# A change to a kernel

A Trainium2 kernel in raw Bass. Each change is traced through the code before it is run; then its result is given, and at the end why.

## The inputs

From the reference program:

~~~python
D_MODEL = 1024
BATCH = 1
SEQ = 512
DEPTH = 2
CHUNK = 64
N_META = 16
N_A = DEPTH // 2
N_B = DEPTH - N_A
D_FF = 2816
POOL_WINDOWS = (2, 4, 8, 16)
N_POOL_GROUPS = len(POOL_WINDOWS)
POOL_GROUP = D_MODEL // N_POOL_GROUPS
N_HEADS = 8
QK_NOPE = 64
QK_ROPE = 32
V_HEAD = 64
KV_RANK = 256
Q_RANK = 384
ROPE_THETA = 10000.0
Q_BLOCK = 128
EPS = 1e-6
DEPTH_2 = 1
HEAD_DIM = 64
W_ATTN = N_HEADS * HEAD_DIM
C_CONF = D_MODEL // 2
CONF_WIDTH = 31
C_SC = D_MODEL // 2
SC_WIDTH = 3
N_BRANCH = 3
D_FF_2 = ((8 * D_MODEL + 2) // 3 + 255) // 256 * 256
BLOCK_Q = 128
SPLIT_SIZES = (W_ATTN, W_ATTN, W_ATTN, C_CONF, C_CONF, C_SC, C_SC, C_SC, N_BRANCH * D_MODEL)
SPLIT_IDX = tuple(int(i) for i in np.cumsum(SPLIT_SIZES)[:-1])
N_IN = int(sum(SPLIT_SIZES))
_drawn_inputs = setup_inputs
def setup_inputs(seed=0):
    out = dict(first_inputs(seed))
    for name, value in second_inputs(seed + 1).items():
        if name != "x":
            out[name + "_2"] = value
    return out
def setup_inputs(seed=0):
    import zlib
    import numpy as np
    out = dict(_drawn_inputs(seed))
    spreads = {}
    factors = {'kv_in_norm': 3.573,
     'kv_latent_norm': 3.584,
     'q_latent_norm': 4.994,
     'q_norm_g_2': 7.58,
     'k_norm_g_2': 7.648,
     'conf_dw_b_2': 5.107,
     'conf_ln_g_2': 3.375,
     'conf_ln_b_2': 8.0,
     'gate_b_2': 8.0}
    for name, (base, spread) in spreads.items():
        noise = np.random.default_rng([zlib.crc32(name.encode()), seed]).standard_normal(out[name].shape)
        drawn = base * np.exp(spread * noise) if base else spread * noise
        out[name] = __import__('jax').numpy.asarray(drawn.astype(out[name].dtype))
    for name, factor in factors.items():
        out[name] = (out[name] * factor).astype(out[name].dtype)
    return out
~~~

## The kernel

This version passes the check below. Parts that the changes do not touch are left out, as marked.

~~~python
from contextlib import ExitStack
import numpy as np
import concourse.bass as bass
from concourse import mybir
F32 = mybir.dt.float32
F32R = mybir.dt.float32r
ALU = mybir.AluOpType
ACT = mybir.ActivationFunctionType
AX_X = mybir.AxisListType.X
P = 128
D = 1024
KD = D // P
SEQ = 512
NT = SEQ // P
NMETA = 16
T1 = SEQ + NMETA
HALF = T1 // 2
CUT = SEQ // 2
# ... lines 19 to 22 left out
KP = KD // 2
# ... lines 24 to 26 left out
RKV, RQ = 256, 384
KKV, KQ = RKV // P, RQ // P
# ... lines 29 to 32 left out
CW = 512
CT = CW // P
CONV, SCW = 31, 3
BRANCHES = (0, 2, 1)
RING = 5
RAW = 6
UW = 1024
SLOTS = 4
WARM = 13
BANK = 512
NEG = -1.0e30
# ... lines 44 to 51 stand in the diff
GAIN = {}
for _n, _k in (("ffn1_norm", 16), ("mix_norm", 16), ("ffn2_norm", 16), ("pool_scale", 8),
# ... lines 54 to 61 left out
        self.value, self.slot, self.known = {}, {}, False
# ... lines 63 to 71 left out
    def at(self, eng, name):
        return self.value[eng, name] if self.known else 1
# ... lines 74 to 95 left out
        for part, pairs in enumerate(PAIRS):
# ... lines 97 to 163 left out
LAST_BANKS = {("V", NH - 2, 0): 7, ("T", NH - 1, 2): 4, ("T", NH - 1, 3): 5, ("V", NH - 1, 0): 3}
# ... lines 165 to 194 left out
    after = {"z": 3, "r": 1, "o": 1}
    order = [quarters.pop(0)]
    for hd in range(NH):
        for what, n in after.items():
# ... lines 199 to 202 left out
def program(nc, w, out, C):
    C.start()
    at = C.at
    ctx = ExitStack()
    with ctx:
        def sem(name):
            return ctx.enter_context(nc.semaphore(name))
        top = [nc.sbuf_base if not callable(nc.sbuf_base) else nc.sbuf_base()]
        limit = nc.sbuf_usable_end if not callable(nc.sbuf_usable_end) else nc.sbuf_usable_end()
        def place(name, shape, dt=F32, at=None):
            size = int(np.prod(shape[1:])) * 4
            size = (size + 31) // 32 * 32
            if at is None:
                at = top[0]
                top[0] += size
                assert top[0] <= limit, (name, top[0], limit)
            return nc.alloc_sbuf_tensor_at(name, list(shape), dt, offset=at)
# ... lines 220 to 224 left out
        top[0] = (top[0] + 31) // 32 * 32
        raw = place("raw", [P, RAW, UW])
        wH = place("wH", [P, RING, UW], F32R)
        wS_at = top[0]
        wL = place("wL", [P, RING, UW], F32R)
        wS = place("wS", [P, RING, UW], F32, wS_at)
# ... lines 231 to 236 stand in the diff
        spH_at = top[0]
        rl = place("rl", [P, T1])
        hbn_at = top[0]
        var = place("var", [P, T1])
        ss = place("ss", [P, T1])
        sd = place("sd", [P, T1])
        z1 = top[0]
        t1 = place("t1", [P, 2, T1])
# ... lines 245 to 250 stand in the diff
        xbytes = {T: 7 * KP * XROW[T] * 4 for T in (T1, SEQ)}
# ... lines 252 to 349 left out
        ps = ctx.enter_context(nc.psum_tensor("ps", [P, 2 * SLOTS, BANK], F32))
# ... lines 351 to 357 stand in the diff
            return ap.rearrange("p (c n) -> p c n", c=2)
# ... lines 359 to 361 left out
        def halves(s, T):
            return ps[:, 2 * s:2 * s + 2, 0:T // 2]
        def scores(hd, i):
            b = C.slot.get(f"mla:S{hd}:{i}", 0)
            w = NMETA + (i + 1) * P
            return ps[:, b:b + (w + BANK - 1) // BANK, :].rearrange("p b n -> p (b n)")[:, 0:w]
        def flat(s):
# ... lines 369 to 374 stand in the diff
            if name.endswith("norm1"):
# ... lines 376 to 382 left out
        dve_done = sem("dve_done")
        act_done = sem("act_done")
        s_x = [sem(f"x_in{k}") for k in range(0, KD, 2)]
        s_c = sem("consts_in")
# ... lines 387 to 403 left out
        def _(sp):
# ... lines 405 to 494 left out
            for c, name in enumerate(("h:f4out:half", f"h:f4out:{KD - 1}")):
                half = slice(c * SEQ // 2, (c + 1) * SEQ // 2)
                sp.wait_ge(dve_done, at("dve", name))
# ... lines 498 to 513 left out
        def _(pe):
            owner = [None] * SLOTS
            count = [0]
            def done(ins, name):
                ins.then_inc(pe_done, 1)
                C.tick("pe", name)
            def free(s):
                if owner[s]:
                    eng, ev = owner[s]
                    pe.wait_ge({"dve": dve_done, "act": act_done}[eng], at(eng, ev))
            def ahead(n):
                return TURN[(count[0] + n) % SLOTS]
            def group(name, reader=None, s=None):
                if s is None:
                    s = ahead(0)
                    count[0] += 1
                free(s)
# ... lines 531 to 545 stand in the diff
                if UNITS[u].raw is None or u in BY_DVE:
                    pe.wait_ge(dve_done, at("dve", f"low:{u}"))
# ... lines 548 to 559 left out
            def stats(name, s, src, lhs, ev):
                pe.wait_ge(dve_done, at("dve", ev))
                for n, ap in enumerate(src):
                    T = ap.shape[1]
                    cuts = [(0, CUT), (CUT, T1)] if T == T1 else [(0, T)]
                    for c, (a, b) in enumerate(cuts):
                        to = CUT if T == T1 and c == 0 else 0
                        ins = nc.tensor.matmul(ps[:, 2 * s + c, to:to + b - a], lhs, ap[:, a:b],
# ... lines 568 to 581 stand in the diff
                TH = T // 2
                bH, bL = blocks[f]
# ... lines 584 to 595 left out
                for p, only in runs:
# ... lines 597 to 600 left out
                    for j, k in ([(j, k) for k in range(KP) for j in range(2)] if p == "g1" else
# ... lines 602 to 604 left out
                        if what == "g" and j == 0:
                            pe.wait_ge(dve_done, at("dve", f"xp:f{f}:{4 * e + k}"))
                        s = slots[what][j]
# ... lines 608 to 613 stand in the diff
                                                       stop=e == 1 and k == KP - 1 and q == 2,
                                                       skip_group_check=True)
# ... lines 616 to 619 left out
            def ffn(f):
                T = ftok(f)
                TH = T // 2
                bH, bL = blocks[f]
                aH, aL = hidden[f]
                turn = 0
                for part, n in enumerate(PAIRS):
                    st = f"gu{f}{part}"
                    for it in range(n):
# ... lines 629 to 634 left out
                        for i, p in enumerate(turns(part, it)):
# ... lines 636 to 642 left out
                            elif p == 6:
                                s = x
                                pe.wait_ge(act_done, at("act", f"{st}:{it}:c1"))
                            elif p == 3:
                                s = y
                                pe.wait_ge(act_done, at("act", f"{st}:{it}:c5"))
                            elif p == 7:
                                s = x
                                pe.wait_ge(act_done, at("act", f"{st}:{it}:c6"))
                            else:
                                s = x
                            for j in range(2):
                                if p == 4:
                                    pe.wait_ge(dve_done, at("dve", f"{st}:{it}:u22{j}"))
                                for k in range(KP):
                                    if part == 0 and it == 1 and j == 0 and p in (4, 5, 6, 7):
                                        pe.wait_ge(dve_done, at("dve", f"x{p}:f{f}:{k}"))
                                    c = k * 2 * P + j * P
                                    wh, wl = (t[:, (u + i) % RING, c:c + P] for t in (wH, wL))
# ... lines 662 to 672 stand in the diff
                    st = f"dn{f}{part}"
                    u = U0[st]
                    order = (3 - x, 1, 2, x)
                    for dg in range(2):
                        sl = []
                        for js in down_steps(n, dg, part):
                            for j in js:
                                weights(u + dg * n + j)
                            for d in range(4):
                                if js[0] == 0:
                                    sl.append(group(f"{st}:{4 * dg + d}", None, order[d]))
                                if f == 4 and part == len(PAIRS) - 1 and dg and d == 3:
# ... lines 685 to 694 left out
                                    continue
                                for fl in range(2 * js[0], 2 * js[-1] + 2):
# ... lines 697 to 709 stand in the diff
                                done(ins, f"{st}:u{dg * n + js[-1]}")
# ... lines 711 to 716 left out
            sl = {}
            def maps(t, gs):
                if t not in sl:
                    sl[t] = group(f"zt:{t}", ("act", f"zt:{t}"))
                for g in gs:
                    for a in range(2):
                        k = 2 * g + a
                        if t == 0:
                            pe.wait_ge(dve_done, at("dve", f"xl:pool:{k}"))
# ... lines 726 to 739 left out
            pe.wait_ge(dve_done, at("dve", f"ss:pool:{KD - 1}"))
# ... lines 741 to 749 left out
            for d in range(KD):
                s = group(f"pool:{d}")
                band = bands[:, d // 2, :]
                for t, (o, end) in enumerate(zout):
                    if d == 0:
                        pe.wait_ge(act_done, at("act", f"zt:{t}"))
                    b0 = (P if t else 0) + o - ztok[t].start
                    for lo, hi in ((o, min(end, CUT)), (max(o, CUT), end)):
                        if lo < hi:
                            bank, b = (0, CUT + lo) if lo < CUT else (1, lo - CUT)
# ... lines 760 to 763 left out
            sl = [group(f"dkv:{d}", ("act", f"clat{d}") if d < KKV else None) for d in range(3)]
            for j in range(4):
                weights(U0["dkv"] + j)
                for d in range(3):
                    for a in range(2):
                        k = 2 * j + a
                        if d == 0:
                            pe.wait_ge(dve_done, at("dve", f"xl:dkv:{k}"))
                        ins = product(sl[d], T1, a * (RKV + P) + d * P, (U0["dkv"] + j) % RING, (xH0[:, k, :], xL0[:, k, :]),
                                      k == 0, k == KD - 1)
                    if j == 3:
# ... lines 775 to 781 stand in the diff
                weights(U0["dq"] + j)
                for k in range(KD):
                    if j == 0:
                        pe.wait_ge(dve_done, at("dve", f"xl:dq:{k}"))
# ... lines 786 to 790 left out
            for d in range(4):
                s = group(f"uk:{d}", ("act", f"kplain{2 * d + 1}"))
                for k in range(KKV):
                    if d == 0:
                        pe.wait_ge(dve_done, at("dve", f"cnl:{k}"))
# ... lines 796 to 909 left out
            def quarter(u, stage, n, e, f, kwait=None, ks=range(4)):
# ... lines 911 to 915 left out
                for k in ks:
                    if kwait and f == 0:
                        pe.wait_ge(dve_done, at("dve", f"xl:{kwait}:{4 * e + k}"))
# ... lines 919 to 933 left out
            def head_stats(n):
                for f in range(2 * n, 2 * n + 2):
                    pe.wait_ge(dve_done, at("dve", f"sql:qk:{f}"))
                    for e, part in enumerate((sqH, sqL)):
                        ins = nc.tensor.matmul(ps[0:2 * NH, 1, :], maskR[:, 0, f * 2 * NH:(f + 1) * 2 * NH],
                                               part[:, f % 2, :], start=f == e == 0, stop=f == NH - 1 and e == 1,
                                               skip_group_check=True)
                    done(ins, f"st:qk:{f}")
            def head_scales(a, b):
                for f in range(a, b):
                    pe.wait_ge(dve_done, at("dve", "hr" if f < 3 else f"qkn{f - 3}"))
                    done(nc.tensor.matmul(ps[:, f % 3 * 2 + 3, :], headsR[0:HROWS, f * P:(f + 1) * P],
                                          hscale[0:HROWS, :], start=True, stop=True), f"hr:{f}")
# ... lines 947 to 955 stand in the diff
                        ins = nc.tensor.matmul(ps[:, 2 * s, t:t + 1], rs[0:1, t * P:(t + 1) * P],
                                               ones[0:1, 0:1], start=t == 0, stop=t == NT - 1,
                                               skip_group_check=True)
                    done(ins, "rcol")
            head_stats(2)
            sl = [group(f"v:{t}") for t in range(NT)]
            for j in range(4):
# ... lines 963 to 977 left out
                if j == 1:
                    pe.wait_ge(act_done, at("act", "heads"))
                if j:
                    head_scales(3 * j - 3, min(3 * j, NH))
            def logits(hd):
                pe.wait_ge(act_done, at("act", f"qpad{hd}"))
                if hd == 0:
                    pe.wait_ge(dve_done, at("dve", f"qkn{NH - 1}"))
                if hd:
                    pe.wait_ge(dve_done, at("dve", f"rd:o2:{hd - 1}"))
# ... lines 988 to 1004 left out
            def values(hd):
                b = ps[:, 2 * NT - 1, :]
                for j in reversed(range(NT)):
                    pe.wait_ge(act_done, at("act", f"a{hd}:{j}"))
# ... lines 1009 to 1023 left out
            for turn, b in enumerate(BRANCHES):
                for p in range(4):
# ... lines 1026 to 1028 left out
                    for e in range(2):
                        s = group(f"y{b}:{2 * p + e}")
                        for k in range(CT):
                            if p == 0 and e == 0:
                                pe.wait_ge(dve_done, at("dve", f"{ready[b]}{k}"))
                            ins = product(s, SEQ, k * 2 * P + e * P, (u + 2) % RING,
                                          (inner[b][0][:, k, :], inner[b][1][:, k, :]),
# ... lines 1036 to 1044 stand in the diff
                sl = [group(f"wo2:{2 * p}"), group(f"wo2:{2 * p + 1}")]
                for e in range(2):
                    weights(u + e)
                    for f in range(2):
                        for k in range(4):
                            if p == 0 and f == 0:
                                pe.wait_ge(dve_done, at("dve", f"mgl{4 * e + k}"))
# ... lines 1052 to 1059 left out
        def _(act):
            def fn(ins, *names):
                ins.then_inc(act_done, 1)
                C.tick("act", *names)
            def on_dve(name):
                act.wait_ge(dve_done, at("dve", name))
# ... lines 1066 to 1068 left out
            def negative(u, name=None):
# ... lines 1070 to 1076 left out
                nc.scalar.activation(wL[:, s, :], raw[:, r % RAW, :], ACT.Copy, scale=-1.0).then_inc(n_done, 1)
            def high(u, name=None):
# ... lines 1079 to 1085 left out
                if r is None:
                    on_dve(f"sum:{u}")
                    nc.scalar.activation(wH[:, s, :], wS[:, s, :], ACT.Copy).then_inc(h_done, 1)
# ... lines 1089 to 1091 left out
                nc.scalar.activation(wH[:, s, :], raw[:, r % RAW, :], ACT.Copy).then_inc(h_done, 1)
            def after(stage, j, name):
# ... lines 1094 to 1099 stand in the diff
                    if k >= 2:
                        on_dve(f"ss:{p}:{k - 2}")
                    fn(nc.scalar.activation(sq[:, k % 2, 0:T], src(p, k), ACT.Square), f"sq:{p}:{k}")
                if gain:
                    fn(nc.scalar.activation((xH0 if T == T1 else xH)[:, k, 0:T], src(p, k), ACT.Copy,
                                            scale=gcol(*gain, k)), f"xh:{p}:{k}")
# ... lines 1106 to 1111 left out
            def plain_block(f, k, gain):
                b = XI[(1, 2)[k // KP]]
                fn(nc.scalar.activation(blocks[f][0][:, b:b + 2, k % KP, :], rows(f, k), ACT.Copy,
                                        scale=gcol(*gain, k)), f"xph:f{f}:{k}")
# ... lines 1116 to 1131 left out
            def prep_blocks(k):
# ... lines 1133 to 1136 left out
                fn(nc.scalar.activation(t2[:, k % 2, 0:SEQ], x2[:, k, :], ACT.Square,
                                        scale=gcol("final_norm", k)), f"sq:final:{k}")
# ... lines 1139 to 1143 left out
            def first_gating(f, gain):
                st, u, T = f"gu{f}0", U0[f"gu{f}0"], ftok(f)
                def silu():
# ... lines 1147 to 1152 stand in the diff
                if f < 2:
                    root(f"f{f}", T)
# ... lines 1155 to 1287 left out
            for k in range(2, KD):
                if k == 6:
                    negative(4)
# ... lines 1291 to 1296 stand in the diff
            fn(nc.scalar.activation(psd, pvar, ACT.Abs_reciprocal_sqrt), "sd:pool")
            on_dve("rs:pool")
            for t in range(NT + 1):
                on_pe(f"zt:{t}")
                fn(nc.scalar.activation(zt[:, t, :], flat(C.slot.get(f"zt:{t}", 0)), ACT.Copy,
                                        scale=prs[:, t:t + 1]), f"zt:{t}")
# ... lines 1303 to 1311 left out
            ffn(1, ("ffn2_norm",), "dkv", ("kv_in_norm",))
# ... lines 1313 to 1318 stand in the diff
                on_pe(f"dkv:{d}")
                fn(nc.scalar.activation(clat[:, d, :], slot(f"dkv:{d}", T1), ACT.Copy), f"clat{d}")
            root("dkv", T1)
            after("dkv", 2, "dkv:u2")
            for k in range(KKV):
                on_dve("ss:dkv:7")
                act.wait_ge(act_done, at("act", f"clat{k}"))
                fn(nc.scalar.activation(sq[:, k, :], clat[:, k, :], ACT.Square), f"sq:kv:{k}")
# ... lines 1327 to 1335 stand in the diff
                fn(nc.scalar.activation(sq[:, k % 2, 0:SEQ], slot(f"dq:{k}", SEQ), ACT.Square), f"sq:cq:{k}")
                fn(nc.scalar.activation(cqH[:, k, 0:SEQ], slot(f"dq:{k}", SEQ), ACT.Copy,
                                        scale=gcol("q_latent_norm", k)), f"cqh:{k}")
# ... lines 1339 to 1359 left out
            for what, hd, i in mla_order() + [("end", 0, 0)]:
# ... lines 1361 to 1387 left out
                elif what == "again":
                    act.wait_ge(act_done, at("act", f"mla:hi{hd}"))
# ... lines 1390 to 1392 left out
            for j in range(4):
                after("wo", j, f"wo:{2 * j + 1}")
                for d in (2 * j, 2 * j + 1):
                    on_dve(f"h:f3:{d}")
                    plain_block(3, d, ("ffn2_norm1",))
# ... lines 1398 to 1404 stand in the diff
                if n == 0:
                    root("final", SEQ)
# ... lines 1407 to 1476 left out
            def layer_norm(p):
# ... lines 1478 to 1486 left out
                elif p == 3:
                    for c in range(CT):
# ... lines 1489 to 1492 left out
                        act.wait_ge(act_done, at("act", f"hbn{c}"))
                        fn(nc.scalar.activation(hbH[:, c, :], hbn[:, c % 2, 0:SEQ], ACT.Copy), f"hbh{c}")
            for turn, b in enumerate(BRANCHES):
# ... lines 1496 to 1501 stand in the diff
                        on_dve(f"rd:gate{b}:{d}")
                        fn(nc.scalar.activation(t2[:, e, 0:SEQ], t1[:, e, 0:SEQ], ACT.Sigmoid,
# ... lines 1504 to 1515 left out
            for p in range(4):
                after("wo2", 2 * p, f"wo2:u{U0['wo2'] + 2 * p}")
                after("wo2", 2 * p + 1, f"wo2:{2 * p + 1}")
                for d in (2 * p, 2 * p + 1):
                    on_dve(f"h:f4:{d}")
                    plain_block(4, d, ("ffn_norm_g_2",))
# ... lines 1522 to 1527 stand in the diff
            V = nc.vector
            def do(ins, *names):
                ins.then_inc(dve_done, 1)
                C.tick("dve", *names)
            def own(name=None):
                dve.wait_ge(dve_done, at("dve", name) if name else C.here("dve"))
            def on_act(name):
                dve.wait_ge(act_done, at("act", name))
            def on_pe(name):
                dve.wait_ge(pe_done, at("pe", name))
            def src(p, k):
# ... lines 1539 to 1631 left out
            def prep_blocks(k):
                on_act(f"sq:final:{k}")
                own()
                for p, total, square in (("final", ss, sq), ("b2", rl, t2)):
                    if k == 0:
                        do(V.tensor_copy(total[:, 0:SEQ], square[:, 0, 0:SEQ]), f"ss:{p}:0")
                    else:
                        do(V.tensor_tensor(total[:, 0:SEQ], total[:, 0:SEQ], square[:, k % 2, 0:SEQ], ALU.add),
                           f"ss:{p}:{k}")
# ... lines 1641 to 1646 stand in the diff
                do(V.tensor_scalar(var[:, 0:T], slot(f"st:{p}", T), 1.0 / n, EPS, ALU.mult, ALU.add),
                   f"rd:st:{p}")
# ... lines 1649 to 1665 left out
            def up_first(f, name):
                T = ftok(f)
                TH = T // 2
# ... lines 1669 to 1674 left out
            def hidden_low(f, name):
                fl = 2 * int(name.split(":")[1])
                aH, aL = hidden[f]
                on_act(name + ":ah")
                do(V.tensor_tensor(aL[:, fl:fl + 2, :], m[:, :, 0:ftok(f)], f32(aH[:, fl:fl + 2, :]), ALU.subtract),
                   name + ":lo")
            def first_gating(f, gain):
# ... lines 1682 to 1697 stand in the diff
                for k in range(KP):
# ... lines 1699 to 1704 stand in the diff
                if f == 1:
# ... lines 1706 to 1899 left out
            for k in range(KP):
                difference(1, k)
                add_square("f1", 2 * k, T1)
                add_square("f1", 2 * k + 1, T1)
            ffn(1, ("ffn2_norm",), "dkv", ("kv_in_norm",))
# ... lines 1905 to 1910 stand in the diff
            dve.wait_ge(s_t, 16)
            on_pe("dkv:2")
# ... lines 1913 to 1921 left out
            for k in range(KKV):
                add_square("kv", k, T1)
# ... lines 1924 to 1929 stand in the diff
                own()
                do(V.scalar_tensor_tensor(var[:, 0:T], slot(f"st:{p}", T), 1.0 / n, rl[:, 0:T],
# ... lines 1932 to 1934 left out
            def latent_rsqrt(p, T):
                rsqrt(rl[:, 0:T], var[:, 0:T], sd[:, 0:T], f"sd:{p}")
                own()
                do(V.tensor_tensor(rl[:, 0:T], rl[:, 0:T], rs[:, 0:T], ALU.mult))
            ffn(2, ("ffn1_norm1",), "dq", ("mix_norm1",))
# ... lines 1940 to 1945 stand in the diff
                if k == 2:
                    scales("dq", SEQ)
# ... lines 1948 to 2014 left out
            for d in range(KD):
# ... lines 2016 to 2021 left out
                if d:
                    plain_block(3, d - 1, ("ffn2_norm1",))
                    add_square("f3", d - 1, SEQ)
            plain_block(3, KD - 1, ("ffn2_norm1",))
# ... lines 2026 to 2032 stand in the diff
            on_pe("st:b2")
# ... lines 2034 to 2153 left out
            for (what, *at_), (following, *coming) in zip(order, order[1:] + [("end",)]):
# ... lines 2155 to 2186 left out
                if what in ("cf", "sc"):
                    n, e, f = at_
                    if since == "z" and hd == NH - 2:
                        wait_taps += ahead[since]
# ... lines 2191 to 2220 left out
            for turn, b in enumerate(BRANCHES):
                for p in range(4):
# ... lines 2223 to 2228 stand in the diff
                        d = 2 * p + e
# ... lines 2230 to 2265 left out
            plain_block(4, KD - 1, ("ffn_norm_g_2",))
# ... lines 2267 to 2272 stand in the diff
    r = np.arange(P)
# ... lines 2274 to 2280 stand in the diff
    c[:, C_MASK:C_MASK + P] = np.where(r[:, None] >= r[None, :], NEG, 0.0)
# ... lines 2282 to 2289 left out
    turn = np.ones((P, 2, T1), np.float32)
# ... lines 2291 to 2295 left out
        turn[p] = cos[p % (DR // 2)], sign * sin[p % (DR // 2)]
# ... lines 2297 to 2307 left out
    for n, (_, k) in GAIN.items():
# ... lines 2309 to 2328 left out
    C = Counts()
    build(C)
    C.known = True
# ... lines 2332 to 2334 left out
~~~

## The check

Each version is built for the chip and then run in the instruction-level simulator with its race detector on. The run must end, and the outputs must be finite and agree with the reference within bounds. A version can fail by a data race, a semaphore race, a deadlock, NaN or inf, wrong values, a read of memory that it has not written, or a refusal by the build. The simulator fills memory that was never written with NaN and refuses most reads of bytes that still belong to an earlier tile.

## Change 1, to the kernel above

~~~diff
--- before.py
+++ after.py
@@ -44,8 +44,8 @@
 MROW, KMETA = 2 * NMETA, 6 * NMETA
 TURN = (3, 1, 2, 0)
 POOL_W = (2, 4, 8, 16)
-C_ID, C_NTRI, C_NONE, C_ONE, C_HEAD, C_MASK = (i * P for i in range(6))
-C_MAIN = 6 * P
+C_ID, C_NTRI, C_NONE, C_HEAD, C_MASK = (i * P for i in range(5))
+C_MAIN = 5 * P
 BAND = 2 * P
 ZSTEP = P - POOL_W[-1]
 TAB_Q, TAB_KEY = range(2)
@@ -231,6 +231,7 @@
         h = place("h", [P, KD, T1])
         x2 = h[:, :, NMETA:T1]
         cst = place("cst", [P, C_MAIN])
+        onesR = place("onesR", [P, P], F32R)
         gains = place("gains", [P, NGAIN])
         gblk = place("gblk", [P, KD])
         rs = place("rs", [P, T1])
@@ -245,6 +246,9 @@
         t2 = place("t2", [P, 2, T1])
         m = place("m", [P, 2, T1])
         sq = place("sq", [P, 2, T1])
+        totals = {"t1": place("t1R", [P, 2, T1], F32R, z1), "t2": place("t2R", [P, 2, T1], F32R, z1 + 2 * T1 * 4),
+                  "sq": place("sqR", [P, 2, T1], F32R, z1 + 6 * T1 * 4)}
+        totals_in = {"dq": "t1", "b2": "t2"}
         small = place("small", [P, 16 + 3 * NH])
         zx = zone(3 * CT * SEQ * 8 + KD * SEQ * 8)
         zs = zone(KD * SEQ * 4)
@@ -351,7 +355,6 @@
         ident = cst[:, C_ID:C_ID + P]
         ntri = cst[:, C_NTRI:C_NTRI + P]
         none_ = cst[:, C_NONE:C_NONE + P]
-        ones = cst[:, C_ONE:C_ONE + P]
         hsum = cst[:, C_HEAD:C_HEAD + P]
         mask = cst[:, C_MASK:C_MASK + P]
         def pairs(ap):
@@ -369,6 +372,7 @@
             return ps[:, 2 * s:2 * s + 2, :].rearrange("p c n -> p (c n)")
         def f32(ap):
             return ap.bitcast(F32)
+        ones = f32(onesR[:, :])
         def gcol(name, k):
             if name == "block2":
                 return gblk[:, k:k + 1]
@@ -531,15 +535,17 @@
                 owner[s] = reader or ("dve", "rd:" + name)
                 C.slot[name] = s
                 return s
-            def product(s, T, wcol, sl, rhs, start, stop):
+            def product(s, T, wcol, sl, rhs, start, stop, halved=False):
                 aH_, aL_ = rhs
                 parts = [(0, CUT), (CUT, T1)] if T == T1 else [(0, T)]
+                if halved:
+                    parts = [(0, T // 2), (T // 2, T)]
                 wh, wl = wH[:, sl, wcol:wcol + P], wL[:, sl, wcol:wcol + P]
                 for n, (lhs, r) in enumerate(((wh, aH_), (wh, aL_), (wl, aH_))):
                     for c, (a, b) in enumerate(parts):
-                        to = CUT if T == T1 and c == 0 else 0
-                        ins = nc.tensor.matmul(ps[:, 2 * s + c, to:to + b - a], lhs, r[:, a:b],
-                                               start=start and n == 0, stop=stop and n == 2,
+                        bank, to = (0, a) if halved else (c, CUT if T == T1 and c == 0 else 0)
+                        ins = nc.tensor.matmul(ps[:, 2 * s + bank, to:to + b - a], lhs, r[:, a:b],
+                                               start=start and n == 0 and not (halved and c), stop=stop and n == 2,
                                                skip_group_check=True)
                 return ins
             def weights(u):
@@ -568,14 +574,26 @@
                                                start=n == 0, stop=n == len(src) - 1,
                                                skip_group_check=True)
                 done(ins, name)
-            def norm_stats(p, T, s):
-                stats(f"st:{p}", s, [ss[:, 0:T]], ones, f"ss:{p}:{KD - 1}")
+            def split_stats(p, T, s):
+                pe.wait_ge(dve_done, at("dve", f"ssl:{p}"))
+                parts = totals[totals_in.get(p, "sq")]
+                cuts = [(0, CUT), (CUT, T1)] if T == T1 else [(0, SEQ)]
+                for e in range(2):
+                    for c, (a, b) in enumerate(cuts):
+                        bank, to = (c, CUT if c == 0 else 0) if T == T1 else (0, a)
+                        ins = nc.tensor.matmul(ps[:, 2 * s + bank, to:to + b - a], onesR[:, :], parts[:, e, a:b],
+                                               start=e == 0, stop=e == 1, skip_group_check=True)
+                done(ins, f"st:{p}")
             N_SS = {"kv": KKV, "cq": KQ}
             def borrow(p, T, s, ev):
-                stats(f"st:{p}", group(f"st:{p}", None, s), [ss[:, 0:T]], ones, ev)
+                s = group(f"st:{p}", None, s)
+                if p == "f0":
+                    stats(f"st:{p}", s, [ss[:, 0:T]], ones, ev)
+                else:
+                    split_stats(p, T, s)
             def ffn_stats(f, s):
                 if f == 0:
-                    pe.wait_ge(s_c, 16)
+                    pe.wait_ge(act_done, at("act", "ones"))
                 borrow(f"f{f}", ftok(f), s, f"ss:f{f}:{KD - 1}")
             def first_iteration(f):
                 T = ftok(f)
@@ -608,6 +626,12 @@
                         c = k * 2 * P + j * P
                         wh, wl = (t[:, (U0[st] + i) % RING, c:c + P] for t in (wH, wL))
                         for q, (lhs, x) in enumerate(((wh, bH), (wh, bL), (wl, bH))):
+                            if f > 1:
+                                ins = nc.tensor.matmul(pairs(ps[:, 2 * s, 0:T]), lhs, x[:, b:b + 2, k, :],
+                                                       start=e == k == q == 0,
+                                                       stop=e == 1 and k == KP - 1 and q == 2,
+                                                       skip_group_check=True)
+                                continue
                             for half in range(2):
                                 ins = nc.tensor.matmul(ps[:, 2 * s + half, 0:TH], lhs, x[:, b + half, k, :],
                                                        start=e == k == q == 0,
@@ -662,11 +686,9 @@
                                     xh, xl = (t[:, XI[p], k, :] for t in (bH, bL))
                                     for q, (lhs, rhs) in enumerate(((wh, xh), (wh, xl), (wl, xh))):
                                         begin = p in (1, 5, 2) and k == q == 0
-                                        again = f > 1 and 0 < part < 3 and begin and p == 2 and it == n - 1 and j == 0
-                                        for _ in range(1 + again):
-                                            ins = nc.tensor.matmul(ps[:, 2 * s + j, 0:TH], lhs, rhs, start=begin,
-                                                                   stop=p in (2, 3, 4) and k == KP - 1 and q == 2,
-                                                                   skip_group_check=True)
+                                        ins = nc.tensor.matmul(ps[:, 2 * s + j, 0:TH], lhs, rhs, start=begin,
+                                                               stop=p in (2, 3, 4) and k == KP - 1 and q == 2,
+                                                               skip_group_check=True)
                                 done(ins, f"{st}:{it}:{p}.{j}")
                             if f == 2 and part == 0 and it == 1 and p == 3:
                                 borrow("kv", T1, 3 - x, f"ss:kv:{KKV - 1}")
@@ -697,13 +719,9 @@
                                     j, e = fl // 2, fl % 2
                                     if dg == 0 and d == 0 and e == 0:
                                         pe.wait_ge(dve_done, at("dve", f"gu{f}{part}:{j}:lo"))
-                                    if f > 2 and part == 0 and dg == 1 and d == 1 and fl == 0:
-                                        nc.tensor.matmul(ps[:, 2 * sl[d], 0:T], wH[:, (u + n) % RING, d * P:d * P + P],
-                                                         aH[:, 0, :], start=True, stop=False,
-                                                         skip_group_check=True)
                                     ins = product(sl[d], T, e * 512 + d * P, (u + dg * n + j) % RING,
-                                                  (aH[:, fl, :], aL[:, fl, :]),
-                                                  fl == 0, fl == 2 * n - 1)
+                                                  (aH[:, fl, :], aL[:, fl, :]), fl == 0, fl == 2 * n - 1,
+                                                  f > 1 and (dg, d, fl // 2) != (0, 0, 0))
                                 if js[-1] == n - 1:
                                     done(ins, f"{st}:{4 * dg + d}")
                             if js[-1] < n - 1:
@@ -775,7 +793,7 @@
                         done(ins, f"dkv:{d}")
                 if j < 3:
                     done(ins, f"dkv:u{j}")
-            norm_stats("dkv", T1, group("st:dkv"))
+            split_stats("dkv", T1, group("st:dkv"))
             ffn(2)
             for j in range(3):
                 s = group(f"dq:{j}")
@@ -947,9 +965,8 @@
             for n in range(4):
                 mpair(U0["qk"] + 2 * n, "qk", n, "b2" if n == 0 else None, n - 2 if n >= 2 else None)
                 if n == 0:
-                    for p, src, n_ahead in (("final", ss, 0), ("b2", rl, 1)):
-                        s = group(f"st:{p}", None, ahead(n_ahead))
-                        stats(f"st:{p}", s, [src[:, 0:SEQ]], ones, f"ss:{p}:{KD - 1}")
+                    for p, n_ahead in (("final", 0), ("b2", 1)):
+                        split_stats(p, SEQ, group(f"st:{p}", None, ahead(n_ahead)))
                 if n == 2:
                     s = group("rcol")
                     for t in range(NT):
@@ -1036,9 +1053,9 @@
                                           k == 0, k == CT - 1)
                         done(ins, f"y{b}:{2 * p + e}")
                     if turn == 1 and p == 0:
-                        stats("st:mean", group("st:mean"), [ss[:, 0:SEQ]], ones, "convs")
+                        split_stats("mean", SEQ, group("st:mean"))
                     if turn == 1 and p == 1:
-                        stats("st:lnv", group("st:lnv"), [ss[:, 0:SEQ]], ones, f"ss:ln:{CT - 1}")
+                        split_stats("lnv", SEQ, group("st:lnv"))
             count[0] = 0
             for p in range(4):
                 u = U0["wo2"] + 2 * p
@@ -1094,6 +1111,10 @@
                 high(U0[stage] + j + RING, name)
             def src(p, k):
                 return x2[:, k, :] if p in ("f2", "dq", "f3", "b2", "f4") else h[:, k, :]
+            def total_high(p, T, ev):
+                on_dve(ev)
+                total = rl if p == "b2" else ss
+                fn(nc.scalar.activation(totals[totals_in.get(p, "sq")][:, 0, 0:T], total[:, 0:T], ACT.Copy), f"ssh:{p}")
             def prep(p, k, gain, T, squares=True):
                 on_dve(f"h:{p}:{k}")
                 if squares:
@@ -1147,6 +1168,8 @@
                     for j in range(2):
                         on_dve(f"{st}:0:g{j}")
                         fn(nc.scalar.activation(t2[:, j, 0:T], t1[:, j, 0:T], ACT.Silu), f"{st}:0:silu{j}")
+                if f == 1:
+                    total_high("f1", T1, f"ss:f1:{KD - 1}")
                 if f:
                     for k in range(KP):
                         block6(f, k)
@@ -1291,6 +1314,8 @@
                 square(0, k)
             for k in range(KP):
                 scaled_block(0, k, ("ffn1_norm",))
+            act.wait_ge(s_c, 16)
+            fn(nc.scalar.activation(onesR[:, :], none_, ACT.Copy, scale=-1.0), "ones")
             high(4)
             ffn(0, ("ffn1_norm",), "pool", ("mix_norm",))
             on_dve("rd:st:pool")
@@ -1313,6 +1338,8 @@
             on_dve(f"h:dkv:{KD - 1}")
             for k in range(KD):
                 plain_block(2, k, ("ffn1_norm1",))
+                if k == 2:
+                    total_high("dkv", T1, f"ss:dkv:{KD - 1}")
                 if k < 2:
                     after("dkv", k, f"dkv:u{k}")
             for d in range(KKV):
@@ -1327,9 +1354,11 @@
             after("dkv", 3, "dkv:2")
             for k in range(KP):
                 scaled_block(2, k, ("ffn1_norm1",))
+            total_high("kv", T1, f"ss:kv:{KKV - 1}")
             ffn(2, ("ffn1_norm1",), "dq", ("mix_norm1",))
             for k in range(KKV):
                 fn(nc.scalar.activation(cnH[:, k, :], clat[:, k, :], ACT.Copy), f"cnh:{k}")
+            total_high("dq", SEQ, f"ss:dq:{KD - 1}")
             for k in range(KQ):
                 after("dq", k, f"dq:{k}")
                 on_dve(f"ss:dq:{KD - 1}" if k < 2 else "ss:cq:0")
@@ -1398,7 +1427,11 @@
                     square(3, d)
             for k in range(KP):
                 scaled_block(3, k, ("ffn2_norm1",))
+                if k == 1:
+                    total_high("f3", SEQ, f"ss:f3:{KD - 1}")
             ffn(3, ("ffn2_norm1",), "final")
+            for p in ("final", "b2"):
+                total_high(p, SEQ, f"ss:{p}:{KD - 1}")
             for n in range(4):
                 after("qk", 2 * n, f"qk:u{U0['qk'] + 2 * n}")
                 after("qk", 2 * n + 1, f"qk:{2 * n + 1}")
@@ -1496,6 +1529,8 @@
                 for p in range(4):
                     j = (turn * 4 + p) * 3
                     after("br", j, f"gate{b}:u{U0['br'] + j}")
+                    if turn == 1 and p < 2:
+                        total_high(("mean", "lnv")[p], SEQ, ("convs", f"ss:ln:{CT - 1}")[p])
                     after("br", j + 1, f"gate{b}:{2 * p + 1}")
                     for e in range(2):
                         d = 2 * p + e
@@ -1522,6 +1557,8 @@
                     square(4, d)
             for k in range(KP):
                 scaled_block(4, k, ("ffn_norm_g_2",))
+                if k == 1:
+                    total_high("f4", SEQ, f"ss:f4:{KD - 1}")
             ffn(4, ("ffn_norm_g_2",))
         @block.vector
         def _(dve):
@@ -1641,6 +1678,10 @@
                 on_act(f"xh:b2:{k}")
                 do(V.scalar_tensor_tensor(xL[:, k, 0:SEQ], x2[:, k, :], gcol("block2", k), f32(xH[:, k, 0:SEQ]),
                                           ALU.mult, ALU.subtract), f"xl:b2:{k}")
+            def total_low(p, T):
+                on_act(f"ssh:{p}")
+                total, parts = rl if p == "b2" else ss, totals[totals_in.get(p, "sq")]
+                do(V.tensor_tensor(parts[:, 1, 0:T], total[:, 0:T], f32(parts[:, 0, 0:T]), ALU.subtract), f"ssl:{p}")
             def variance(p, T, n):
                 on_pe(f"st:{p}")
                 own()
@@ -1682,16 +1723,19 @@
                 st, u, T = f"gu{f}0", U0[f"gu{f}0"], ftok(f)
                 name = f"{st}:0"
                 r = norm(f).rearrange("p (c n) -> p c n", c=2)
+                def both(what):
+                    s = C.slot.get(f"{name}:{what}", 0)
+                    return halves(s, T) if f < 2 else pairs(ps[:, 2 * s, 0:T])
                 def gates():
                     for j in range(2):
                         on_pe(f"{name}:g2.{j}")
-                        do(V.tensor_tensor(pairs(t1[:, j, 0:T]), halves(C.slot.get(f"{name}:g{j}", 0), T), r, ALU.mult),
+                        do(V.tensor_tensor(pairs(t1[:, j, 0:T]), both(f"g{j}"), r, ALU.mult),
                            f"rd:{name}:g{j}", f"{name}:g{j}")
                 def ups():
                     for j in range(2):
                         on_pe(f"{name}:u2.{j}")
                         on_act(f"{name}:silu{j}")
-                        do(V.scalar_tensor_tensor(pairs(m[:, j, 0:T]), halves(C.slot.get(f"{name}:u{j}", 0), T), -1.0,
+                        do(V.scalar_tensor_tensor(pairs(m[:, j, 0:T]), both(f"u{j}"), -1.0,
                                                   pairs(t2[:, j, 0:T]), ALU.mult, ALU.mult),
                            f"rd:{name}:u{j}", *([f"{name}:m"] if j else []))
                 own()
@@ -1699,6 +1743,8 @@
                     if f == 0 and k == KP // 2:
                         variance(f"f{f}", T, D)
                     sum6(f, k, gain)
+                if f == 1:
+                    total_low("f1", T)
                 if f:
                     for k in range(KP):
                         block6(f, k)
@@ -1905,6 +1951,8 @@
             own()
             for k in range(KD):
                 plain_block(2, k, ("ffn1_norm1",))
+                if k == 2:
+                    total_low("dkv", T1)
                 if k < 3:
                     after("dkv", k, f"dkv:u{k}")
             variance("dkv", T1, D)
@@ -1924,6 +1972,7 @@
             after("dkv", 3, "dkv:2")
             for k in range(KP):
                 difference(2, k)
+            total_low("kv", T1)
             def latent_scales(p, n, T):
                 do(V.tensor_tensor(rl[:, 0:T], rs[:, 0:T], rs[:, 0:T], ALU.mult))
                 on_pe(f"st:{p}")
@@ -1940,6 +1989,7 @@
             for k in range(KKV):
                 on_act(f"cnh:{k}")
                 do(V.tensor_tensor(cnL[:, k, :], clat[:, k, :], f32(cnH[:, k, :]), ALU.subtract), f"cnl:{k}")
+            total_low("dq", SEQ)
             do(V.memset(f32(vmeta[:, :]), 0.0))
             do(V.memset(f32(pmT[:, :, :]), 0.0))
             for k in range(KQ):
@@ -2026,7 +2076,11 @@
             add_square("f3", KD - 1, SEQ)
             for k in range(KP):
                 difference(3, k)
+                if k == 2:
+                    total_low("f3", SEQ)
             ffn(3, ("ffn2_norm1",), "final")
+            for p in ("final", "b2"):
+                total_low(p, SEQ)
             on_pe(f"qk:u{U0['qk']}")
             do(V.memset(f32(hscale[0:HROWS, :]), 0.0))
             variance("final", SEQ, D)
@@ -2223,6 +2277,8 @@
                     own()
                     for e in range(2):
                         scaled(t1[:, e, 0:SEQ], f"gate{b}:{2 * p + e}", SEQ)
+                    if turn == 1 and p < 2:
+                        total_low(("mean", "lnv")[p], SEQ)
                     if turn == 0:
                         taps(6)
                     for e in range(2):
@@ -2267,6 +2323,8 @@
             add_square("f4", KD - 1, SEQ)
             for k in range(KP):
                 difference(4, k)
+                if k == 2:
+                    total_low("f4", SEQ)
             ffn(4, ("ffn_norm_g_2",))
 def _constants():
     c = np.zeros((P, C_MAIN), np.float32)
@@ -2274,7 +2332,6 @@
     c[:, C_ID:C_ID + P] = np.eye(P)
     c[:, C_NTRI:C_NTRI + P] = -(r[:, None] >= r[None, :]).astype(np.float32)
     c[:, C_NONE:C_NONE + P] = -1.0
-    c[:, C_ONE:C_ONE + P] = 1.0
     for f in range(NH):
         for e in range(2):
             c[e * DV:(e + 1) * DV, C_HEAD + f * 2 * NH + 2 * f + e] = 1.0
~~~

### Trace

1. Hunks in order.
 - Constants: `C_ONE` goes, and `C_MAIN` becomes 5*P.
 - SBUF: `onesR` [P,P] F32R is added. `totals` aliases t1, t2 and sq as F32R.
 - `ones` becomes `f32(onesR)`.
 - `product` gains `halved`, with two 256-column writes into one bank.
 - `split_stats` replaces `norm_stats`, most of `borrow`, and the final/b2/mean/lnv `stats`.
 - `ffn_stats(0)` waits for ACT "ones" in place of `s_c`.
 - `first_iteration` for f > 1 makes one 512-column matmul into bank 2s.
 - The `again` repeats and one extra down matmul go.
 - ACT adds `total_high` (ssh:*) and the "ones" write. DVE adds `total_low` (ssl:*), and `both` reads the new layout.
 - `_constants` drops the ones column block.

2. Space and offsets. `cst` loses 128*4 = 512 bytes and `onesR` adds 512, so the net is 0. t1 takes 2*528*4 = 4224 bytes = 132*32, with no rounding. The fields start at z1, z1+4224 (t2), z1+8448 (m) and z1+12672 (sq). The aliases at z1, z1+2*T1*4 and z1+6*T1*4 match t1, t2 and sq exactly, and explicit offsets leave `top` alone.

3. Is `onesR` right and written before use? `Copy(none_, scale=-1.0)` gives 1.0, exact in any rounding. ACT waits `s_c` for `none_`. PE waits "ones" before st:f0, and every printed later use follows on the same PE queue. The removed `pe.wait_ge(s_c, 16)` is covered transitively, because ACT waited for `s_c` before that tick. The warm-up code and the SP order of the constant load are left out, so an earlier use of `ones`, or a constant load behind unit 4, cannot be checked.

4. Can "ones" cycle? DVE stops in `variance("f0")` at k == 2 of `sum6`. PE's st:f0 needs "ones". ACT reaches "ones" right after `scaled_block(0, 3)`, ahead of `high(4)` and `ffn(0)`. Nothing printed makes those blocks depend on st:f0.

5. `halved` accumulation. For fl == 0, n == 0, c == 0, start=True writes columns 0..255. The Trainium skill's PSUM page says that flag clears the bits of the whole 2 KiB bank. c == 1 has start=False and finds clear bits at 256..511, so it overwrites. All later passes have set bits and add. `bank, to = (0, a)` gives 0 and 256, and r[:, a:b] matches. At (dg, d, fl//2) == (0, 0, 0), fl 0 and 1 go unhalved over [0,512) of the same bank 2s. fl 2 onward is halved with start=False, so the layouts agree. T is 512 for f > 1, hence the T1 branch is never mixed in.

6. First iteration, f > 1. Output `pairs(ps[:, 2*s, 0:512])` is [P,2,256] in one bank, and `x[:, b:b+2, k, :]` is [P,2,256]. That is 512 columns, the bank limit. Start holds only for e == k == q == 0. Readers: `both` returns `pairs(ps[:, 2*s, 0:T])` for f >= 2, used by `gates` and `ups`. Later iterations still write bank 2s+j per column tile. Does anything else read the old halves? The printed first-iteration readers are these two, both changed.

7. `split_stats` shapes. For T1, c == 0 goes to bank 2s at 256..511 and c == 1 to bank 2s+1 at 0..271, as `stats` did. For SEQ it is one run of 512. e == 0 starts and e == 1 adds the low part. Both operands are F32R, and the value is high + low, near fp32.

8. Removed repeats. Each `again` issued the same start=True product twice, so one is equivalent. The removed down matmul was itself overwritten by the product's start. Neither carried a wait.

9. f1 handoff. ACT `total_high` waits ss:f1:7, after DVE has read both sq halves, then writes sq[:,0]. DVE `total_low` waits ssh:f1 and writes sq[:,1]. ACT issues it before `block6`, and DVE after `sum6`. ss:f1:7 was ticked before DVE entered `ffn(1)`, so no cycle shows.

10. dkv then kv, which reuse sq. ACT runs k = 0, 1, 2 and then ssh:dkv. DVE does blocks 0..2 and then `total_low`, before `after("dkv", 2)`. PE reaches split_stats after all dkv products. Could sq:kv:0 overwrite sq[:,0] while PE reads it? `root("dkv", T1)` stands first. Its body is unseen, but sd comes from var, whose tick is rd:st:dkv, and `variance` has `on_pe(f"st:{p}")`. For kv, ss:kv:1 follows both sq reads, and ACT and DVE convert before `ffn(2)`. PE borrows in iteration 1, and later sq writes in that ffn come behind later PE ticks.

11. dq goes into t1 because sq:cq:0 and sq:cq:1 need sq. ACT writes t1[:,0] after ss:dq:7, which is past the gating uses of t1. DVE writes t1[:,1] in its own queue before the cq adds alter ss. The PE lines for dq/cq are left out: a `borrow` with "cq" would find no ssl:cq. This stays open and unproven.

12. final and b2. sq and t2 have both been consumed by ss:final:7 and ss:b2:7, and each `total_high` waits on its own event. b2 takes its total from rl on both engines. PE computes ahead(0), ahead(1) as before, with explicit s leaving `count` unchanged. Of the DVE ticks in `prep_blocks` it needs only xl:b2 before that point.

13. f3 and f4. ACT waits ss:f3:7 after `scaled_block` 1. DVE ticks `add_square(…, 7)` before any `difference`, and calls `total_low` after k == 2. f4 is identical.

14. mean and lnv. At turn 1, p 0, DVE calls `total_low("mean")` after the gate scaling, and it needs "convs". At p 1 lnv needs ss:ln:3, while PE's st:mean comes at the end of p 0. If "convs" falls in turn 0 (`taps(6)` over four trips) and the squares at the end of p 0, both are earlier on DVE. The ticking lines are left out. A tick after the new call would be a hang.

15. Same-engine ordering. `total_low` reads ss right after adds on DVE. ssh:* was reached through a wait on that very add, so the completion is covered.

16. Weighing. No printed line yields a fault. The riskiest new access is the sq reuse for dkv against sq:kv, closed by `root("dkv", T1)` behind `variance`'s `on_pe`. The residual risks are the hidden cq call, the "convs" placement and the constant-load order. The forecast is a pass.

Verdict before the run: it passes the check (chance of passing: 78 in 100).

### Result

The version passed the check. It also gave the right result on a Trainium2 chip.

## Why change 1 passed

A near version read memory that it had not written, or went out of bounds:

~~~text
RuntimeError: Attempt to read data for sbuf tensor cst_54 (id: 11) accessed memory that's potentially conflicting with
  - onesR_147 (line 219, 
~~~

From that version to this one (the hunks that bear on the fault; 9 others are left out):

~~~diff
--- before.py
+++ after.py
@@ -45,6 +45,6 @@
 TURN = (3, 1, 2, 0)
 POOL_W = (2, 4, 8, 16)
-C_ID, C_NTRI, C_NONE, C_ONE, C_HEAD, C_MASK = (i * P for i in range(6))
-C_MAIN = 6 * P
+C_ID, C_NTRI, C_NONE, C_HEAD, C_MASK = (i * P for i in range(5))
+C_MAIN = 5 * P
 BAND = 2 * P
 ZSTEP = P - POOL_W[-1]
@@ -231,6 +231,6 @@
         h = place("h", [P, KD, T1])
         x2 = h[:, :, NMETA:T1]
-        cst_at = top[0]
         cst = place("cst", [P, C_MAIN])
+        onesR = place("onesR", [P, P], F32R)
         gains = place("gains", [P, NGAIN])
         gblk = place("gblk", [P, KD])
@@ -356,6 +356,4 @@
         ntri = cst[:, C_NTRI:C_NTRI + P]
         none_ = cst[:, C_NONE:C_NONE + P]
-        ones = cst[:, C_ONE:C_ONE + P]
-        onesR = place("onesR", [P, P], F32R, cst_at + C_ONE * 4)[:, :]
         hsum = cst[:, C_HEAD:C_HEAD + P]
         mask = cst[:, C_MASK:C_MASK + P]
@@ -375,4 +373,5 @@
         def f32(ap):
             return ap.bitcast(F32)
+        ones = f32(onesR[:, :])
         def gcol(name, k):
             if name == "block2":
@@ -593,5 +594,5 @@
             def ffn_stats(f, s):
                 if f == 0:
-                    pe.wait_ge(s_c, 16)
+                    pe.wait_ge(act_done, at("act", "ones"))
                 borrow(f"f{f}", ftok(f), s, f"ss:f{f}:{KD - 1}")
             def first_iteration(f):
@@ -1314,8 +1315,9 @@
             for k in range(KP):
                 scaled_block(0, k, ("ffn1_norm",))
+            act.wait_ge(s_c, 16)
+            fn(nc.scalar.activation(onesR[:, :], none_, ACT.Copy, scale=-1.0), "ones")
             high(4)
             ffn(0, ("ffn1_norm",), "pool", ("mix_norm",))
             on_dve("rd:st:pool")
-            fn(nc.scalar.activation(onesR, ones, ACT.Copy), "onesR")
             fn(nc.scalar.activation(psd, pvar, ACT.Abs_reciprocal_sqrt), "sd:pool")
             on_dve("rs:pool")
@@ -2326,5 +2333,4 @@
     c[:, C_NTRI:C_NTRI + P] = -(r[:, None] >= r[None, :]).astype(np.float32)
     c[:, C_NONE:C_NONE + P] = -1.0
-    c[:, C_ONE:C_ONE + P] = 1.0
     for f in range(NH):
         for e in range(2):
~~~

The change could most easily have broken in how the F32R ones matrix shares memory with the fp32 constants. Here it has its own bytes, `onesR = place("onesR", [P, P], F32R)`. The `C_ONE` block leaves `cst`, and every fp32 use goes through `ones = f32(onesR[:, :])`. ACT fills it from `none_` after `act.wait_ge(s_c, 16)`, and PE waits for "ones" before st:f0.

The near version placed `onesR` at `cst_at + C_ONE * 4`, inside `cst`. It kept `ones = cst[:, C_ONE:C_ONE + P]` and wrote `onesR` through the second name after "rd:st:pool". Its message says a read for `cst` touched memory "potentially conflicting with" `onesR`. The instruction is not named. Likely it is a read of `ones` after that write, such as `ones[0:1, 0:1]` in "rcol".

The deciding rule comes from the message and the task: most reads under a name whose bytes now belong to another tensor are refused. `totals` also overlays t1, t2 and sq. There `total_high` and `total_low` write the F32R name, and the printed readers, `split_stats` and `total_low`, use that same name. No printed hunk between the two versions touches those overlays, though 9 hunks are left out. The chip run gave the right result. The near version on a chip was not run.

The trace in hindsight. Steps 2 and 3 decided it: separate bytes for `onesR`, filled before the first printed use. They did not state why sharing `cst` bytes would fail, nor test the `totals` overlays for which name each read uses. Recounted: 4224 = 132*32, offset 12672 = 6*528*4, columns 256..511 and 0..271.

Left-out lines carry step 4 (independence of the earlier blocks from st:f0), step 10 (`root`), step 11 ("past the gating uses of t1", cq), step 12 ("needs only xl:b2", with the body of `mpair` unseen) and step 14 ("convs"). The pass settles for this program that no missing "ssl:cq" is waited for, that "convs" does not hang, and that the constant-load order is sound.

To carry over. When a matrix gains an F32R view beside its fp32 one, check whether the two names are separate allocations over the same bytes, and whether any read uses the old name after a write through the new one. A bitcast of one allocation, as in `f32(onesR[:, :])`, avoided that here.
